# A change to a kernel

A Trainium2 kernel in Tile. Each change is traced through the code before it is run; then its result is given, and at the end why.

## The inputs

From the reference program:

~~~python
D_MODEL = 1024
BATCH = 1
SEQ = 512
DEPTH = 1
MIX_WIDTH = D_MODEL
DIFF_WIDTH = MIX_WIDTH // 2
MLA_WIDTH = MIX_WIDTH - DIFF_WIDTH
DIFF_HEADS = 4
DIFF_HEAD_DIM = DIFF_WIDTH // DIFF_HEADS // 2
DIFF_V_DIM = 2 * DIFF_HEAD_DIM
MLA_HEADS = 4
MLA_V_DIM = MLA_WIDTH // MLA_HEADS
MLA_NOPE_DIM = 128
MLA_ROPE_DIM = 64
MLA_QK_DIM = MLA_NOPE_DIM + MLA_ROPE_DIM
MLA_Q_RANK = 256
MLA_KV_RANK = 128
ROPE_THETA = 10000.0
DIFF_Q_COLS = DIFF_HEADS * 2 * DIFF_HEAD_DIM
DIFF_K_COLS = DIFF_HEADS * 2 * DIFF_HEAD_DIM
DIFF_V_COLS = DIFF_HEADS * DIFF_V_DIM
IN_SPLITS = (DIFF_Q_COLS, DIFF_K_COLS, DIFF_V_COLS, MLA_Q_RANK, MLA_KV_RANK, MLA_ROPE_DIM)
IN_WIDTH = sum(IN_SPLITS)
IN_OFFSETS = tuple(int(o) for o in np.cumsum(IN_SPLITS)[:-1])
N_EXPERTS = 32
TOP_K = 4
D_FF_EXPERT = D_MODEL
SWIGLU_LIMIT = 7.0
SWIGLU_ALPHA = 1.702
MOE_BLOCK = 128
Q_BLOCK = 128
LN_EPS = 1e-5
SUBLN_EPS = 1e-5
MLA_RMS_EPS = 1e-6
DN_ALPHA = (2.0 * DEPTH) ** 0.25
def setup_inputs(seed: int = 0) -> dict:
    key = jax.random.key(seed)
    ks = jax.random.split(key, 24)
    f32 = jnp.float32
    L, D, E, F = DEPTH, D_MODEL, N_EXPERTS, D_FF_EXPERT
    def nrm(k, shape, scale):
        return jax.random.normal(k, shape, f32) * scale
    return {
        "x": nrm(ks[0], (BATCH, SEQ, D), 1.0),
        "positions": jnp.broadcast_to(jnp.arange(SEQ, dtype=jnp.int32), (BATCH, SEQ)),
        "w_in": nrm(ks[1], (L, D, IN_WIDTH), D ** -0.5),
        "lambda_q1": nrm(ks[2], (L, DIFF_HEAD_DIM), 0.1),
        "lambda_k1": nrm(ks[3], (L, DIFF_HEAD_DIM), 0.1),
        "lambda_q2": nrm(ks[4], (L, DIFF_HEAD_DIM), 0.1),
        "lambda_k2": nrm(ks[5], (L, DIFF_HEAD_DIM), 0.1),
        "subln_g": 1.0 + nrm(ks[6], (L, DIFF_V_DIM), 0.02),
        "mla_q_norm_g": 1.0 + nrm(ks[7], (L, MLA_Q_RANK), 0.02),
        "w_uq": nrm(ks[8], (L, MLA_Q_RANK, MLA_HEADS * MLA_QK_DIM), MLA_Q_RANK ** -0.5),
        "mla_kv_norm_g": 1.0 + nrm(ks[9], (L, MLA_KV_RANK), 0.02),
        "w_ukv": nrm(ks[10], (L, MLA_KV_RANK, MLA_HEADS * (MLA_NOPE_DIM + MLA_V_DIM)), MLA_KV_RANK ** -0.5),
        "w_o": nrm(ks[11], (L, MIX_WIDTH, D), MIX_WIDTH ** -0.5 * DN_BETA),
        "ln1_g": 1.0 + nrm(ks[12], (L, D), 0.02),
        "ln1_b": nrm(ks[13], (L, D), 0.02),
        "w_router": nrm(ks[14], (L, D, E), D ** -0.5),
        "b_router": nrm(ks[15], (L, E), 0.01),
        "w_gate_up": nrm(ks[16], (L, E, D, 2 * F), D ** -0.5),
        "b_gate_up": nrm(ks[17], (L, E, 2 * F), 0.01),
        "w_down": nrm(ks[18], (L, E, F, D), F ** -0.5 * DN_BETA),
        "b_down": nrm(ks[19], (L, E, D), 0.01),
        "ln2_g": 1.0 + nrm(ks[20], (L, D), 0.02),
        "ln2_b": nrm(ks[21], (L, D), 0.02),
    }
def setup_inputs(seed=0):
    import zlib
    import numpy as np
    out = dict(_drawn_inputs(seed))
    spreads = {}
    factors = {'lambda_k2': 4.123,
     'subln_g': 15.747,
     'mla_q_norm_g': 8.0,
     'mla_kv_norm_g': 8.0,
     'b_router': 4.527,
     'b_gate_up': 8.0,
     'b_down': 8.0,
     'ln2_g': 8.728,
     'ln2_b': 8.118}
    for name, (base, spread) in spreads.items():
        noise = np.random.default_rng([zlib.crc32(name.encode()), seed]).standard_normal(out[name].shape)
        drawn = base * np.exp(spread * noise) if base else spread * noise
        out[name] = __import__('jax').numpy.asarray(drawn.astype(out[name].dtype))
    for name, factor in factors.items():
        out[name] = (out[name] * factor).astype(out[name].dtype)
    return out
~~~

## The kernel

This version passes the check below. Parts that the changes do not touch are left out, as marked.

~~~python
import math
from contextlib import ExitStack
import numpy as np
import concourse.bass as bass
import concourse.tile as tile
from concourse import mybir
F32 = mybir.dt.float32
F32R = mybir.dt.float32r
BF = mybir.dt.bfloat16
I32 = mybir.dt.int32
U32 = mybir.dt.uint32
AF = mybir.ActivationFunctionType
ALU = mybir.AluOpType
AX = mybir.AxisListType
PSUM = bass.MemoryType.PSUM
DRAM = bass.MemoryType.DRAM
P = 128
S = 512
D = 1024
NT = S // P
KD = D // P
E = 32
FF = 1024
TOPK = 4
# ... lines 25 to 28 left out
SUBLN_EPS = 1e-5
SW = 1.702
LIM = 7.0
# ... lines 32 to 47 stand in the diff
def _two_pi_parts():
    parts, rest = [], 2.0 * math.pi
    for _ in range(4):
        e = math.floor(math.log2(rest)) - 5
        c = math.floor(rest / 2.0 ** e) * 2.0 ** e
        parts.append(c)
# ... lines 54 to 56 left out
def constants():
    c = np.zeros((P, C_END), np.float32)
    def put(name, v):
        a, b = _cols[name]
        c[:len(v), a:b] = v
# ... lines 62 to 66 left out
    put("pc", np.where(p[:, None] // E == np.arange(NT)[None, :], p[:, None] % E, -1))
    put("pm", np.where(p[:, None] // (2 * E) == np.arange(2)[None, :], p[:, None] % E, -1))
    put("iota1", np.broadcast_to(p + 1.0, (P, P)))
    put("ut", p[:, None] < p[None, :])
    tok = p[:, None] + P * np.arange(NT)[None, :]
    v1, v2 = S - tok, TOPK * (S - tok)
    put("rh", np.stack([v1 // 128 * 128, v1 % 128, v2 // 256 * 256, v2 % 256 + 1], -1).reshape(P, 16))
# ... lines 74 to 105 stand in the diff
        while self.nc <= min(i, len(self.src) - 1):
            for _ in self.pieces(4 if self.nc == 0 else self.kn.parts):
                pass
        self.ahead()
    def pieces(self, pieces, in_ring=False):
        kn, i = self.kn, self.nc
# ... lines 112 to 123 stand in the diff
        self.at += 1
        self.conv_to(i + la)
# ... lines 126 to 131 stand in the diff
        self.la_conv, self.parts = 2, 1
        self.loop = True
    def tap(self, name, t):
# ... lines 135 to 142 left out
        self.slots[j] = pool.tile([P, 2048], dt, name=f"raw{j}", tag=f"raw{j}")
        return self.slots[j]
    def release(self, *tiles):
        for t in tiles:
            j, = [j for j, s in self.slots.items() if s is t]
            del self.slots[j]
            self.free.append(j)
    def release_all(self):
        self.slots, self.free = {}, list(range(self.nslots))
    def convert(self, t, a, n, in_ring):
        nc = self.nc
        if in_ring:
            self.limit = NRAW
            hi, lo = self.in_ring = self.raw_slot(F32R), self.raw_slot(F32R)
        else:
            hi = self.hp.tile([P, 2048], F32R, name="whi", tag="whi")
            lo = self.hp.tile([P, 2048], F32R, name="wlo", tag="wlo")
        w = a * n
        def step(j, pieces):
            js = slice(w * j // pieces, w * (j + 1) // pieces)
            nc.scalar.copy(hi[:, js], t[:, js])
            nc.vector.tensor_tensor(lo[:, js], t[:, js], hi[:, js].bitcast(F32), op=ALU.subtract)
        return (hi[:, :w].rearrange("p (a n) -> p a n", a=a), lo[:, :w].rearrange("p (a n) -> p a n", a=a)), step
    def mm3(self, out, l, r, start, stop):
        nc = self.nc
        nc.tensor.matmul(out, l[0], r[0], start=start, stop=False)
        nc.tensor.matmul(out, l[0], r[1], start=False, stop=False)
        nc.tensor.matmul(out, l[1], r[0], start=False, stop=stop)
    def split(self, dst, src, scale=None):
# ... lines 172 to 185 left out
    def tp(self, shape=(P, 512), dt=F32):
        return self.pt.tile(list(shape), dt, name="tp", tag="tp")
# ... lines 188 to 191 left out
        s2 = self.sin[:, t, None, 32:].to_broadcast([P, n, 32])
        b = self.work.tile([P, 512], F32, name="rope_b", tag="rope_b", bufs=1)
        bv = b[:, :n * 64].rearrange("p (n d) -> p n d", d=64)
        nc.vector.tensor_tensor(dst, src, c, op=ALU.mult)
# ... lines 196 to 198 left out
    def bcast(self, ap, n, off=0):
        return bass.AP(tensor=ap.tensor, offset=ap.offset + off, ap=[[0, P], [1, n]])
    def percol(self, ap, n):
        return bass.AP(tensor=ap.tensor, offset=ap.offset, ap=[[1, P], [P, n]])
    def setup(self, ctx):
        nc, tc, i = self.nc, self.tc, self.i
        self.cp = ctx.enter_context(tc.tile_pool(name="const", bufs=1))
        self.sm = ctx.enter_context(tc.tile_pool(name="small", bufs=2))
        self.hp = ctx.enter_context(tc.tile_pool(name="hilo", bufs=3))
        self.ring = ctx.enter_context(tc.tile_pool(name="ring", bufs=1))
        self.nslots = NRAW
        self.release_all()
        self.limit = 6
        self.dp = ctx.enter_context(tc.tile_pool(name="dram", bufs=1, space=DRAM))
        self.x1d = self.dp.tile([S, D], F32, name="x1d")
        self.yd = self.dp.tile([S * TOPK, D], F32, name="yd")
        self.st = Stream(self)
        w_in = i["w_in"][0]
        for c0, c1 in ((1536, 1984), (512, 1024), (0, 512), (1024, 1536)):
            for h in range(2):
                self.st.add(w_in[h * 512:(h + 1) * 512, c0:c1].rearrange("(a p) n -> p a n", p=P), 4, c1 - c0)
            if c0 == 512:
                self.st.add(i["w_uq"][0].rearrange("(a p) n -> p a n", p=P), 2, 768)
                self.st.add(i["w_ukv"][0].rearrange("(a p) n -> p a n", p=P), 1, 1024)
        w_o = i["w_o"][0]
# ... lines 224 to 235 stand in the diff
        tmp = self.tmp = self.hp.tile([P, 2048], F32, name="tmp", tag="wlo")
        nc.sync.dma_start(cst, i["consts"][:, :C_KEEP])
        nc.gpsimd.dma_start(tmp[:, :C_END - C_KEEP], i["consts"][:, C_KEEP:])
        self.c = {k: cst[:, a:b] if b <= C_KEEP else tmp[:, a - C_KEEP:b - C_KEEP] for k, (a, b) in _cols.items()}
        self.ident = self.c["ident"]
        self.pos_i = self.cp.tile([P, NT], I32, name="pos_i")
# ... lines 242 to 251 left out
    def sincos(self, wp):
        nc = self.nc
        pos = self.tmp[:, 904:904 + NT]
# ... lines 255 to 264 left out
        parts = _two_pi_parts()
# ... lines 266 to 318 left out
            xh = w.tile([P, KD, S], F32R, name="xh")
            xl = w.tile([P, KD, S], F32R, name="xl")
# ... lines 321 to 376 left out
            junk = w.tile([P, 256], BF, name="junk")
# ... lines 378 to 461 left out
    def attention(self):
        nc, tc, i = self.nc, self.tc, self.i
        with ExitStack() as cx:
# ... lines 465 to 513 left out
                    mx = self.sm.tile([P, 1], F32, name="mx", tag="mx", bufs=8)
# ... lines 515 to 553 left out
                        junk = w.tile([P, P], BF, name="junk", tag="junk")
# ... lines 555 to 639 left out
            def convert():
                while conv:
                    if next(conv[0], self) is not self:
                        return
                    conv.pop(0)
            done, started, ended, drain = [], [], 0, 0
# ... lines 646 to 648 left out
            for n, (unit, finished) in enumerate(PLAN):
# ... lines 650 to 667 left out
                if unit < 0:
# ... lines 669 to 671 left out
                    elif drain == 2:
# ... lines 673 to 703 left out
    def ln_apply(self, z, st, g, b):
        nc = self.nc
        mv, rs = st
        for n in range(2):
            ns = slice(n * 512, (n + 1) * 512)
# ... lines 709 to 715 left out
    def route_setup(self):
        nc = self.nc
        cp = self.cp
        self.utb = cp.tile([P, P], BF, name="utb")
        self.oneb = cp.tile([P, P], BF, name="oneb")
# ... lines 721 to 726 stand in the diff
        nc.gpsimd.tensor_copy(self.maskw[:, 384:], self.c["mask"])
        self.mhalf = cp.tile([P, 4], F32, name="mhalf")
        nc.gpsimd.memset(self.mhalf, -0.5)
        self.sel = cp.tile([P, NT, E], BF, name="sel")
        self.rk1 = cp.tile([P, NT, E], F32, name="rk1")
        self.gates = cp.tile([P, NT, TOPK], F32, name="gates")
        self.ixf = cp.tile([P, NT, TOPK], F32, name="ixf")
# ... lines 734 to 736 left out
    def route(self, q, ps, br):
        nc, sm = self.nc, self.sm
        lg = sm.tile([P, E], F32, name="lg", tag="lg")
        nc.vector.tensor_tensor(lg, ps[:, :E], br, op=ALU.add)
        mx = sm.tile([P, 8], F32, name="mx8", tag="mx8")
        ix = sm.tile([P, 8], U32, name="ix8", tag="ix8")
# ... lines 743 to 747 left out
            nc.vector.tensor_scalar(wk[:, k], self.c["iotae"], self.ixf[:, q, k:k + 1], float(k + 1),
                                    op0=ALU.is_equal, op1=ALU.mult)
# ... lines 750 to 753 left out
        self.top = mx
    def route2(self, q):
        nc, sm = self.nc, self.sm
        mx = self.top
        nm = sm.tile([P, 1], F32, name="nm", tag="nm")
        gs = sm.tile([P, 1], F32, name="gs", tag="gs")
# ... lines 760 to 768 left out
        ps = self.tp()
        before = sorted(range(NT), key=lambda t: ORDER.rindex(str(t)))
        before = before[:before.index(q)]
# ... lines 772 to 775 left out
    def build(self):
        nc, tc = self.nc, self.tc
        with ExitStack() as ctx:
# ... lines 779 to 787 left out
            self.me = ctx.enter_context(tc.tile_pool(name="me", bufs=1))
            self.xg = [self.me.tile([P, D], F32, name=f"xg{j}") for j in range(2)]
# ... lines 790 to 798 left out
    def moe(self, ctx):
        nc, tc, i = self.nc, self.tc, self.i
        mp = self.mp = ctx.enter_context(tc.tile_pool(name="moe", bufs=1))
        self.pa = ctx.enter_context(tc.tile_pool(name="pa", bufs=3, space=PSUM))
        self.pt = ctx.enter_context(tc.tile_pool(name="pt3", bufs=2, space=PSUM))
        self.biasr = mp.tile([P, 1536], F32R, name="biasr")
        self.v = mp.tile([P, E], F32, name="v")
        self.vi = mp.tile([1, E], I32, name="vi")
        self.oh = mp.tile([P, 2, E], F32, name="oh")
# ... lines 808 to 814 stand in the diff
        self.free.append(NRAW)
# ... lines 816 to 823 stand in the diff
                if b == 0 and k > 0:
                    next(perm, None)
                if b == 1 and k == 0:
                    for _ in perm:
                        pass
                    self.prep((2, 0))
# ... lines 830 to 886 stand in the diff
        if self.loop:
            self.overflow_loop()
        self.tap("yd", self.yd)
# ... lines 890 to 920 stand in the diff
        for t in range(NT):
            nc.vector.tensor_scalar(bd[:, t * E:(t + 1) * E], v, self.c["pc"][:, t:t + 1], None, op0=ALU.is_equal)
        yield
        ps = self.tp()
        for j in range(2):
            src = back if j == 1 else arrays[j].rearrange("p t e -> p (t e)")
            nc.tensor.transpose(ps[:, j * P:(j + 1) * P], src, self.ident)
# ... lines 928 to 930 left out
        ps = self.tp()
        for j in range(2):
            js = slice(j * P, (j + 1) * P)
# ... lines 934 to 937 left out
    def bias_load(self):
# ... lines 939 to 942 left out
        gu, dn = i["b_gate_up"][0], i["b_down"][0]
        self.braw = []
        for parts, tag in ((((0, gu[:, :FF]),), "s"), (((0, gu[:, FF:1536]), (1, gu[:, 1536:])), "u"),
                           (((1, dn),), "y")):
# ... lines 947 to 951 left out
    def bias_part(self, n):
# ... lines 953 to 955 left out
        for g, c, w in (((0, 0, 1024),), ((0, 1024, 512), (1, 0, 512)), ((1, 512, 1024),))[n]:
            rows, rest = slice(64 * g, 64 * g + 64), slice(64 * g + 32, 64 * g + 64)
            cs = slice(c, c + w)
            nc.scalar.copy(b[rows, cs], t[rows, :w])
            nc.gpsimd.tensor_tensor(b[rest, cs], t[rest, :w], b[rest, cs].bitcast(F32), op=ALU.subtract)
    def acc(self):
        return self.pa.tile([P, D], F32, name="acc", tag="acc")
    def prep(self, u):
        for t in range(NT):
            self.prep_tile(u, t)
    def prep_tile(self, u, t):
        nc = self.nc
        B = self.blk.setdefault(u, {})
# ... lines 969 to 978 stand in the diff
        for j in range(2):
            oh = B["oh"][j] if "oh" in B else self.oh[:, j, b:b + 1]
            B["sel"].append(self.mp.tile([P, P], F32R, name="selw", tag="selw", bufs=6))
            self.nc.vector.tensor_scalar(B["sel"][j], self.oneb, oh, None, op0=ALU.mult)
    def prep2(self, u):
        nc = self.nc
        B = self.blk[u]
        m = B["mk"] = B.pop("m")
        ps = self.tp()
        for t in range(NT):
            rh = B["rh"][:, t] if "rh" in B else self.rh[:, t, u[0]]
            nc.tensor.matmul(ps[:, :4], m[:, t], rh, start=t == 0, stop=t == NT - 1)
# ... lines 991 to 1009 stand in the diff
        gs = slice(4 * g, 4 * g + 4)
        hi, lo = dst[0][:, gs], dst[1][:, gs]
        tps = self.tp()
        for k in range(4):
            nc.tensor.transpose(tps[:, k * P:(k + 1) * P], src[:, k * P:(k + 1) * P], self.ident)
        v = tps.rearrange("p (k t) -> p k t", k=4)
        nc.scalar.activation(hi, v, AF.Copy, scale=1.0 if scale is None else scale)
        if scale is None:
            nc.vector.tensor_tensor(lo, v, hi.bitcast(F32), op=ALU.subtract)
        else:
            nc.vector.scalar_tensor_tensor(lo, v, scale, hi.bitcast(F32), op0=ALU.mult, op1=ALU.subtract)
# ... lines 1021 to 1181 stand in the diff
        for j in range(2):
            B["oh"].append(mp.tile([P, 1], F32, name="ohj", tag=f"ohj{j}"))
            nc.vector.tensor_scalar(B["oh"][j], self.c["pm"][:, j:j + 1], 0.0, oh[:, 2:3], op0=ALU.is_ge, op1=ALU.mult)
        self.ei = mp.tile([1, 1], I32, name="ei", tag="ei")
        nc.vector.tensor_copy(self.ei, oh[:1, 1:2])
        at = mp.tile([P, E], F32, name="oat", tag="oat")
        nc.vector.tensor_scalar(at, self.v, oh[:, 1:2], None, op0=ALU.is_equal)
        atb = at[:, None, :].to_broadcast([P, NT, E])
        tmp = mp.tile([P, NT, E], F32, name="otmp", tag="otmp")
        rk = B["rk"] = mp.tile([P, NT], F32, name="ork", tag="ork")
        nc.vector.tensor_tensor(tmp, self.rk1, atb, op=ALU.mult)
        self.reduce_add(rk, tmp)
        nc.vector.tensor_scalar(rk, rk, oh[:, 0:1], None, op0=ALU.subtract)
        rh = B["rh"] = mp.tile([P, NT, 4], BF, name="orh", tag="orh")
        nc.vector.tensor_copy(rh, self.c["rh"].rearrange("p (t c) -> p t c", t=NT))
        nc.vector.tensor_tensor(tmp, self.rh[:, :, :, 3], atb, op=ALU.mult)
        self.reduce_add(rh[:, :, 3], tmp)
# ... lines 1199 to 1201 left out
                                                  max_val=E - 1)
        return self.reg[b]
# ... lines 1204 to 1222 stand in the diff
        n = nc.values_load(self.nloop[:1, :1], min_val=0, max_val=NPAIR)
        keep = self.st
# ... lines 1225 to 1231 stand in the diff
            self.prep2(u)
            self.gather(u)
# ... lines 1234 to 1241 stand in the diff
            self.tail_again()
        self.st = keep
    def tail_gb(self, n):
        nc = self.nc
        if n == 0:
            gb = self.gb = self.spare(F32)
            self.lng2, self.lnb2 = gb[:, :D], gb[:, D:]
        ps = self.tp()
# ... lines 1250 to 1261 left out
        nc.vector.tensor_reduce(self.gw, gk, axis=AX.X, op=ALU.add)
# ... lines 1263 to 1275 left out
    def tail_more(self):
        yv = self.yd.rearrange("(t p k) d -> t p (k d)", p=P, k=TOPK)
        while len(self.ys) < 2 * NT and self.used < self.nslots:
            t, j = divmod(len(self.ys), 2)
            self.ys.append(self.raw_slot())
            self.nc.sync.dma_start(self.ys[-1], yv[t, :, j * 2 * D:(j + 1) * 2 * D])
    def tail(self, b):
        nc = self.nc
        B = self.blk[b, 0]
        one = self.one
        dg = self.dg
        mt = one[:, 1536:].rearrange("p (t s) -> p t s", t=NT)
        sm = self.sm
        mf = self.mp.tile([P, NT, P], F32, name="mf", tag="s")
        nc.gpsimd.tensor_copy(mf, B["mk"])
        ps = self.tp()
# ... lines 1292 to 1296 left out
        nc.vector.tensor_copy(tok[:, :1], B["idx"][:, 0:1])
        nc.vector.tensor_scalar(tok[:, :1], tok[:, :1], 1.0, None, op0=ALU.add)
        tok4 = sm.tile([P, NT], F32, name="tok4")
        nc.vector.tensor_scalar(tok4, self.c["kv"], -float(P), tok[:, :1], op0=ALU.mult, op1=ALU.add)
# ... lines 1301 to 1397 left out
~~~

## The check

Each version is built for the chip and then run in the instruction-level simulator with its race detector on. The run must end, and the outputs must be finite and agree with the reference within bounds. A version can fail by a data race, a semaphore race, a deadlock, NaN or inf, wrong values, a read of memory that it has not written, or a refusal by the build. The simulator fills memory that was never written with NaN and refuses most reads of bytes that still belong to an earlier tile. Tile gives a tile its slot at its first write; tiles of one tag take their slots in the order in which the code first writes them, while other ready work may be reordered; a deadlock over slots is found when the kernel is built.

## Change 1, to the kernel above

~~~diff
--- before.py
+++ after.py
@@ -32,16 +32,32 @@
 SILU_LIM = SW * LIM / (1.0 + math.exp(-SW * LIM))
 NEG = -3.0e38
 MAGIC = 12582912.0
-NPAIR = 3 * E
-DBL = (10, 21)
+NPAIR = 4 * E
 NRAW = 11
-ORDER = "03000000330333313221121111122222"
+KINDS = "HHTLHLHLLDLTHLHLHLLDLTHLHTHLHHLH"
+UNITS = {"D": "HL", "H": "H", "L": "L", "T": "T"}
+WAYS = {"H": 1, "L": 2, "T": 4}
+SLOTS = {k: P // w for k, w in WAYS.items()}
+CAP = {k: sum(SLOTS[u] for u in v) for k, v in UNITS.items()}
+assert len(KINDS) == E and KINDS[:2] == "HH" and KINDS[-1] == "H"
+assert all(set(KINDS[b - 2:b] + KINDS[b + 1:b + 3]) <= set("LT") for b in range(E) if KINDS[b] == "D")
+def units(b):
+    return [(b, j) for j in range(len(UNITS[KINDS[b]]) if b < E else 1)]
+def kind(u):
+    return UNITS[KINDS[u[0]]][u[1]] if u[0] < E else "H"
+def ways(u):
+    return WAYS[kind(u)]
+def halved(b):
+    ks = [kind(u) for u in units(b)]
+    return "H" in ks, ks != ["H"]
+ORDER = "03000000330333313221111121122222"
 FINISH = "00011021111111101220110211120110211"
 PLAN = [(int(ORDER[n]) if n < len(ORDER) else -1, int(c)) for n, c in enumerate(FINISH)]
 _cols = {}
 _n = 0
 for _name, _w in (("ident", P), ("pc", NT), ("pm", 2), ("rh", 16), ("e1", 34), ("dsel", P), ("off", 2),
-                  ("iotae", E), ("kv", TOPK), ("invf", 32), ("iota1", P), ("ut", P), ("mask", P)):
+                  ("iotae", E), ("kv", TOPK), ("part", 3), ("rankpos", E), ("cappos", E), ("keys", E), ("ec", 1),
+                  ("invf", 32), ("iota1", P), ("iotas", 2 * P), ("ut", P), ("mask", P)):
     _cols[_name] = (_n, _n + _w)
     _n += _w
 C_KEEP, C_END = _cols["invf"][0], _n
@@ -74,32 +90,37 @@
     q = np.arange(NPAIR)
     e1 = np.zeros((NPAIR, 34))
     e1[:, :E] = q[:, None] % E == np.arange(E)[None, :]
-    e1[:, 32] = P * (q // E + 1)
+    e1[:, 32] = P * (q // E)
     e1[:, 33] = q % E
     put("e1", e1)
     put("dsel", p[None, :] % E == q[:, None] % E)
     put("off", np.broadcast_to(np.array([S, S * TOPK]), (P, 2)))
     put("iotae", np.broadcast_to(np.arange(E), (P, E)))
+    put("iotas", np.broadcast_to(np.concatenate([p % 64, p % 32]) + 1.0, (P, 2 * P)))
+    put("part", p[:, None] // np.array([P, 64, 32]))
+    by_room = [0, 1] + sorted(range(2, E), key=lambda b: -CAP[KINDS[b]])
+    rank = np.zeros(E)
+    rank[by_room] = np.arange(E)
+    put("rankpos", np.broadcast_to(rank, (P, E)))
+    put("cappos", np.broadcast_to([CAP[k] for k in KINDS], (P, E)))
+    put("keys", np.broadcast_to(np.where(np.arange(E) < 2, 2.0 ** (21 - np.arange(E)), 0) + E - 1 - np.arange(E), (P, E)))
+    put("ec", np.where(p < E, p, 0)[:, None])
     put("kv", np.broadcast_to(np.arange(TOPK), (P, TOPK)))
     return c
 class Stream:
     def __init__(self, kn):
         self.kn, self.src, self.raw, self.cv = kn, [], {}, {}
         self.nd = self.nc = self.at = 0
-    def add(self, src, a, n):
-        self.src.append((src, a, n))
+    def add(self, src, a, n, use=(True, False)):
+        self.src.append((src, a, n, use))
     def ahead(self, most=None):
         kn = self.kn
         while self.nd < len(self.src) and kn.used < kn.limit and (most is None or self.nd <= most):
-            src, a, n = self.src[self.nd]
+            src, a, n, use = self.src[self.nd]
             t = kn.raw_slot()
             v = t[:, :a * n].rearrange("p (a n) -> p a n", a=a)
             src = src() if callable(src) else src
-            if isinstance(src, list):
-                for j, s in enumerate(src):
-                    kn.nc.sync.dma_start(v[:, j].rearrange("p (g m) -> p g m", g=2), s)
-            else:
-                kn.nc.sync.dma_start(v, src)
+            kn.nc.sync.dma_start(v, src)
             self.raw[self.nd] = (t, a, n)
             self.nd += 1
     def conv_to(self, i):
@@ -112,12 +133,18 @@
         self.ahead()
         self.nc += 1
         t, a, n = self.raw.pop(i)
-        self.cv[i], step = kn.convert(t, a, n, in_ring)
-        for j in range(pieces):
-            step(j, pieces)
-            if j < pieces - 1:
-                yield
-        kn.release(t)
+        split, whole = self.src[i][3]
+        parts = (None, None)
+        if split:
+            parts, step = kn.convert(t, a, n, in_ring)
+        self.cv[i] = (*parts, t[:, :a * n].rearrange("p (a n) -> p a n", a=a), t) if whole else parts
+        if split:
+            for j in range(pieces):
+                step(j, pieces)
+                if j < pieces - 1:
+                    yield
+        if not whole:
+            kn.release(t)
         self.ahead()
     def take(self, la=0):
         i = self.at
@@ -126,6 +153,10 @@
         return self.cv.pop(i)
     def next(self):
         return self.take(self.kn.la_conv)
+    def done(self, wc):
+        if len(wc) > 2:
+            self.kn.release(wc[3])
+            self.ahead()
 class Kernel:
     def __init__(self, tc, ins, out, dbg=None):
         self.tc, self.nc, self.i, self.out, self.dbg = tc, tc.nc, ins, out, dbg
@@ -224,12 +255,9 @@
         for h in range(4):
             self.st.add(w_o[h * 256:(h + 1) * 256].rearrange("(a p) n -> p a n", p=P), 2, 1024)
         self.blk, self.reg = {}, {}
-        self.phases = []
         for b in range(E):
-            self.phases += [(b, 0), (b, 1)] if b in DBL else [(b, None)]
-        for b, h in self.phases:
-            self.add_gu(self.st, b, h)
-            if h != 1 and b > 0:
+            self.add_gu(self.st, b)
+            if b > 0:
                 self.add_d(self.st, b - 1)
         self.add_d(self.st, E - 1)
         cst = self.cp.tile([P, C_KEEP], F32, name="cst")
@@ -721,6 +749,9 @@
         self.iob = cp.tile([P, P], BF, name="iob")
         nc.gpsimd.tensor_copy(self.utb, self.c["ut"])
         nc.gpsimd.tensor_copy(self.iob, self.c["iota1"])
+        iobs = cp.tile([P, 2 * P], BF, name="iobs")
+        nc.gpsimd.tensor_copy(iobs, self.c["iotas"])
+        self.iow = {1: self.iob, 2: iobs[:, :P], 4: iobs[:, P:]}
         nc.gpsimd.memset(self.oneb, 1.0)
         self.maskw = cp.tile([P, 512], BF, name="maskw")
         nc.gpsimd.memset(self.maskw[:, :384], 0.0)
@@ -808,7 +839,6 @@
         nc.gpsimd.tensor_copy(self.v, self.c["iotae"])
         for j in range(2):
             nc.gpsimd.tensor_scalar(self.oh[:, j], self.v, self.c["pm"][:, j:j + 1], None, op0=ALU.is_equal)
-        phases = self.phases
         self.load_xT((0, 0))
         self.bias_load()
         self.nslots += 1
@@ -816,8 +846,7 @@
         self.limit = self.nslots
         self.parts = 2
         perm, over = self.permute(), self.overflow_setup()
-        for i, (b, h) in enumerate(phases):
-            after = phases[i + 1] if i + 1 < len(phases) else (None, None)
+        for b in range(E):
             def between(k):
                 if b == 0 and k in (2, 4, 6):
                     self.bias_part(k // 2 - 1)
@@ -830,57 +859,34 @@
                 if b == 1 and k == 2:
                     self.prep2((2, 0))
                     self.gather((2, 0))
-                if k == 1 and h != 1:
+                if k == 1:
                     self.prep_sel(b)
-                if b > 0 and h != 1 and b + 2 < E:
-                    if k == (3 if b == 1 else 1):
-                        self.prep((b + 2, 0))
-                    if k == (5 if b == 1 else 4):
-                        self.prep2((b + 2, 0))
-                        self.gather((b + 2, 0))
-                    if k == 5 and b + 2 in DBL:
-                        self.prep((b + 2, 1))
-                    if k == 6 and b + 2 in DBL:
-                        self.prep2((b + 2, 1))
-                        self.gather((b + 2, 1))
-                if k == 3:
-                    if h == 1:
-                        self.load_aT_half(b, 0)
-                    elif b > 0:
-                        (self.load_aT_half if b - 1 in DBL else self.load_aT)(b - 1, 1)
-                if k == 5 and h == 1:
-                    self.load_xT((b + 1, 0), True)
+                if b > 0 and b + 2 < E:
+                    for u in units(b + 2):
+                        if k == ((5 if u[1] else 3 if b == 1 else 1)):
+                            self.prep(u)
+                        if k == ((6 if u[1] else 5 if b == 1 else 4)):
+                            self.prep2(u)
+                            self.gather(u)
+                if k == 3 and b > 0:
+                    self.load_aT(b - 1)
                 if b == E - 1 and k > 3:
                     self.tail_gb(k - 4)
                 if k > 4 and b > 1:
                     next(over, None)
-            if b + 2 in DBL or b == E - 2:
+            if b == E - 2:
                 self.limit -= 1
-            if after[1] == 0:
-                self.limit -= 1
-            if h == 0:
-                self.limit -= 2
-            if h is None:
-                self.gu(b, between)
-                self.swiglu(b)
-            else:
-                self.gu_half(b, h, between)
-                self.swiglu_half(b, h)
-            if "xs" in self.blk[b, 0]:
-                self.release(self.blk[b, 0]["xs"])
-            if h == 1:
-                self.release(self.blk[b, 1]["xs"])
-            if h != 1 and after[0] is not None:
-                if after[1] != 1:
-                    self.load_xT((after[0], 0))
-            if h != 1 and b > 0:
-                def within(k):
-                    if k == 2 and after[1] == 0:
-                        self.load_xT((after[0], 1), True)
-                self.down(b - 1, within)
+            self.gu(b, between)
+            for u in units(b):
+                self.swiglu(u)
+            if b + 1 < E:
+                for u in units(b + 1):
+                    self.load_xT(u)
+            if b > 0:
+                self.down(b - 1)
                 self.y_out(b - 1)
         b = E - 1
-        self.load_aT(b, 1)
+        self.load_aT(b)
         self.tail_load()
         self.down(b)
         self.tail(b)
@@ -890,31 +896,37 @@
     def permute(self):
         nc, mp = self.nc, self.mp
         y = mp.tile([P, D], F32, name="y", tag="y", bufs=2)
-        cc, a, bd = y[:, :E], y[:, E:2 * E], y[:, P:2 * P]
+        bd = y[:, P:2 * P]
         flat, back = y[:, 256:512], y[:, 512:640]
+        cc, key, gt, mt, junk = (y[:, 640 + E * j:640 + E * (j + 1)] for j in range(5))
+        col = mp.tile([P, 4], F32, name="pcol")
+        self.cnt, kcol, rank, cap = (col[:, j:j + 1] for j in range(4))
+        self.first = mp.tile([P, 2], F32, name="first")
         arrays = (self.rk1, self.rh[:, :, :, 3])
         nc.gpsimd.tensor_copy(back.rearrange("p (t e) -> p t e", t=NT), arrays[1])
         ps = self.tp()
         for t in range(NT):
             nc.tensor.matmul(ps[:, :E], self.oneb, self.sel[:, t], start=t == 0, stop=t == NT - 1)
         yield
-        sm = self.sm
-        mx = sm.tile([P, 8], F32, name="mx8", tag="mx8")
-        ix = sm.tile([P, 8], U32, name="ix8", tag="ix8")
+        own = self.c["e1"][:, :E]
+        def pick(out, row):
+            nc.vector.scalar_tensor_tensor(junk, row, 1.0, own, op0=ALU.mult, op1=ALU.mult, accum_out=out)
         nc.vector.tensor_copy(cc, ps[:, :E])
-        nc.vector.memset(cc[:, :2], -1.0)
-        nc.vector.max(mx, cc)
-        nc.vector.max_index(ix, mx, cc)
-        top = self.heavy = mp.tile([P, 2], F32, name="heavy")
-        nc.vector.tensor_copy(top, ix[:, :2])
+        nc.vector.scalar_tensor_tensor(key, cc, float(E), self.c["keys"], op0=ALU.mult, op1=ALU.add)
+        pick(self.cnt, cc)
+        pick(kcol, key)
+        nc.vector.tensor_scalar(gt, key, kcol, None, op0=ALU.is_gt)
+        nc.vector.tensor_reduce(rank, gt, axis=AX.X, op=ALU.add)
+        nc.vector.tensor_scalar(mt, self.c["rankpos"], rank, None, op0=ALU.is_equal)
         yield
-        d = sm.tile([P, 1], F32, name="pmd")
+        ps = self.tp()
+        nc.tensor.matmul(ps[:, :E], self.c["ec"].to_broadcast([P, P]), mt, start=True, stop=True)
+        nc.vector.scalar_tensor_tensor(junk, mt, 1.0, self.c["cappos"], op0=ALU.mult, op1=ALU.mult, accum_out=cap)
+        nc.vector.tensor_tensor(self.first[:, :1], cap, self.c["e1"][:, 32:33], op=ALU.add)
+        nc.vector.tensor_copy(self.first[:, 1:], self.c["e1"][:, 33:34])
+        yield
         v = self.v
-        for j, pos in enumerate(DBL):
-            nc.vector.tensor_scalar(a, v, top[:, j:j + 1], None, op0=ALU.is_equal)
-            nc.vector.scalar_tensor_tensor(a, self.c["iotae"], float(pos), a, op0=ALU.is_equal, op1=ALU.subtract)
-            nc.vector.tensor_tensor(d, top[:, j:j + 1], v[:, pos:pos + 1], op=ALU.subtract)
-            nc.vector.scalar_tensor_tensor(v, a, d, v, op0=ALU.mult, op1=ALU.add)
+        nc.vector.tensor_copy(v, ps[:, :E])
         nc.vector.tensor_copy(self.vi, v[:1])
         for j in range(2):
             nc.vector.tensor_scalar(self.oh[:, j], v, self.c["pm"][:, j:j + 1], None, op0=ALU.is_equal)
@@ -969,10 +981,12 @@
         if "m" not in B:
             B["m"] = self.me.tile([P, NT, P], BF, name="m", tag="m", bufs=2)
         col = B["rk"][:, t:t + 1] if "rk" in B else self.rk1[:, t, u[0]:u[0] + 1]
+        io = self.iow[ways(u)]
         if u[1]:
-            nc.vector.tensor_scalar(B["m"][:, t], self.iob, float(P), col, op0=ALU.add, op1=ALU.is_equal)
+            nc.vector.tensor_scalar(B["m"][:, t], io, float(SLOTS[kind((u[0], 0))]), col, op0=ALU.add,
+                                    op1=ALU.is_equal)
         else:
-            nc.vector.tensor_scalar(B["m"][:, t], self.iob, col, None, op0=ALU.is_equal)
+            nc.vector.tensor_scalar(B["m"][:, t], io, col, None, op0=ALU.is_equal)
     def prep_sel(self, b):
         B = self.blk[b, 0]
         B["sel"] = []
@@ -991,19 +1005,25 @@
         v = self.me.tile([P, 2], F32, name="lv", tag="lv")
         nc.vector.tensor_reduce(v, ps[:, :4].rearrange("p (a b) -> p a b", a=2), axis=AX.X, op=ALU.add)
         B["idx"] = self.me.tile([P, 2], I32, name="idx", tag="idx", bufs=6)
-        nc.vector.tensor_tensor(B["idx"], self.c["off"], v, op=ALU.subtract)
+        n = ways(u)
+        if n > 1:
+            nc.vector.tensor_tensor(v, self.c["off"], v, op=ALU.subtract)
+            part = self.c["part"][:, n // 2:n // 2 + 1].to_broadcast([P, 2])
+            nc.vector.scalar_tensor_tensor(B["idx"], v, float(n), part, op0=ALU.mult, op1=ALU.add)
+        else:
+            nc.vector.tensor_tensor(B["idx"], self.c["off"], v, op=ALU.subtract)
+    @staticmethod
+    def rows(d, n):
+        return d.rearrange("s (a n) -> (s a) n", a=n) if n > 1 else d
     def gather(self, u):
         nc = self.nc
         B = self.blk[u]
-        if u[1]:
-            B["gs"] = self.spare(F32)
-        B["xg"] = B["gs"][:, :D] if u[1] else self.xg[u[0] % 2]
+        n = ways(u)
+        B["xg"] = self.xg[(u[0] + 1) % 2][:, 512:] if u[1] else self.xg[u[0] % 2][:, :D // n]
         nc.gpsimd.indirect_dma_start(
-            out=B["xg"], out_offset=None, in_=self.x1d,
-            in_offset=bass.IndirectOffsetOnAxis(ap=B["idx"][:, 0:1], axis=0), bounds_check=S - 1, oob_is_err=False)
-    def pair(self, tag, slot=None):
-        if slot is not None:
-            return tuple(slot[:, j * D:(j + 1) * D].rearrange("p (k t) -> p k t", k=KD) for j in range(2))
+            out=B["xg"], out_offset=None, in_=self.rows(self.x1d, n),
+            in_offset=bass.IndirectOffsetOnAxis(ap=B["idx"][:, 0:1], axis=0), bounds_check=n * S - 1, oob_is_err=False)
+    def pair(self, tag):
         return tuple(self.mp.tile([P, KD, P], F32R, name=tag + c, tag=tag + c) for c in "hl")
     def to_T(self, dst, g, src, scale=None):
         nc = self.nc
@@ -1021,161 +1041,161 @@
     def spare(self, dt=F32R):
         self.limit += 1
         return self.raw_slot(dt)
-    def load_xT(self, u, spare=False):
+    def operand(self, u, tag, src, scale=None):
+        n = ways(u)
+        if n == 1:
+            t = self.pair(tag)
+            for g in range(2):
+                self.to_T(t, g, src[:, g * 512:(g + 1) * 512], scale)
+            return t
+        nc, w = self.nc, D // n
+        t = self.mp.tile([P, w // P, n, P // n], F32, name=tag + "s", tag={"xT": "aTl", "aT": "xTl"}[tag] if u[1] else tag + "h")
+        tps = self.tp()
+        for k in range(w // P):
+            nc.tensor.transpose(tps[:, k * P:(k + 1) * P], src[:, k * P:(k + 1) * P], self.ident)
+        nc.scalar.activation(t, tps[:, :w].rearrange("p (k h s) -> p k h s", k=w // P, h=n), AF.Copy,
+                             scale=1.0 if scale is None else scale)
+        return t
+    def load_xT(self, u):
         B = self.blk[u]
-        if spare:
-            B["xs"] = self.spare()
-        B["xT"] = self.pair("xT", B.get("xs"))
-        for g in range(2):
-            self.to_T(B["xT"], g, B["xg"][:, g * 512:(g + 1) * 512])
-        if u[1]:
-            self.release(B["gs"])
-    def load_aT(self, b, _):
-        B = self.blk[b, 0]
-        B["aT"] = self.pair("aT")
-        for g in range(2):
-            self.to_T(B["aT"], g, B["a"][:, g * 512:(g + 1) * 512], 1.0 / SW)
-    def load_aT_half(self, b, h):
-        for j in range(2):
-            B = self.blk[b, j]
-            if h == 0:
-                if j:
-                    B["as"] = self.spare()
-                B["aT"] = self.pair("aT", B.get("as"))
-            self.to_T(B["aT"], h, B["a"], 1.0 / SW)
+        B["xT"] = self.operand(u, "xT", B["xg"])
+    def load_aT(self, b):
+        for u in units(b):
+            B = self.blk[u]
+            B["aT"] = self.operand(u, "aT", B["a"], 1.0 / SW)
     def mm_bias(self, o, b, c, start, stop):
         j, c = divmod(c, 1536)
         self.nc.tensor.matmul(o, self.blk[b, 0]["sel"][j], self.biasr[:, c:c + 512], start=start, stop=stop)
+    def mm_parts(self, u, o, lT, rs, start, stop):
+        n = P // ways(u)
+        for i, r in enumerate(rs):
+            self.nc.tensor.matmul(o[n * i:n * i + n], lT, r, start=start, stop=stop)
+    def bias_parts(self, u, o, cs, w, start, stop):
+        n = P // ways(u)
+        for i, c in enumerate(cs):
+            j, c = divmod(c, 1536)
+            self.nc.tensor.matmul(o[n * i:n * i + n], self.blk[u[0], 0]["sel"][j].bitcast(F32)[:, :n],
+                                  self.biasr.bitcast(F32)[:, c:c + w], start=start, stop=stop)
     def gu(self, b, between):
-        B = self.blk[b, 0]
-        B["g"] = [self.acc(), self.acc()]
-        xh, xl = B["xT"]
+        for u in units(b):
+            self.blk[u]["g"] = [self.acc() for _ in range(2 if ways(u) == 1 else 1)]
         for k in range(KD):
             between(k)
-            wh, wl = self.st.next()
-            for h in range(2):
+            wc = self.st.next()
+            last = k == KD - 1
+            for u in units(b):
+                B, n = self.blk[u], ways(u)
+                if n == 1:
+                    (xh, xl), (wh, wl) = B["xT"], wc[:2]
+                    for h in range(2):
+                        for g in range(2):
+                            c = g * FF + h * 512
+                            o = B["g"][h][:, g * 512:(g + 1) * 512]
+                            self.mm3(o, (xh[:, k], xl[:, k]), (wh[:, 0, c:c + 512], wl[:, 0, c:c + 512]), k == 0,
+                                     False)
+                            if last:
+                                self.mm_bias(o, b, c, False, True)
+                    continue
+                lT, acc, w = B["xT"][:, k % (KD // n), k // (KD // n)], B["g"][0], FF // n
+                wg = wc[2][:, 0].rearrange("p (g q m) -> p g q m", g=2, q=n)
+                if n == 4:
+                    self.mm_parts(u, acc[:, :512].rearrange("p (g m) -> p g m", g=2), lT,
+                                  [wg[:, :, i] for i in range(n)], k == 0, False)
                 for g in range(2):
-                    c = g * FF + h * 512
-                    o = B["g"][h][:, g * 512:(g + 1) * 512]
-                    self.mm3(o, (xh[:, k], xl[:, k]), (wh[:, 0, c:c + 512], wl[:, 0, c:c + 512]), k == 0, False)
-                    if k == KD - 1:
-                        self.mm_bias(o, b, c, False, True)
-    def gu_half(self, b, h, between):
-        Bs = [self.blk[b, j] for j in range(2)]
-        for B in Bs:
-            B["g"] = self.acc()
-        for q in range(KD // 2):
-            between(2 * q)
-            between(2 * q + 1)
-            wh, wl = self.st.next()
-            for B in Bs:
-                xh, xl = B["xT"]
+                    gs = slice(g * w, (g + 1) * w)
+                    if n == 2:
+                        self.mm_parts(u, acc[:, gs], lT, [wg[:, g, i] for i in range(n)], k == 0, False)
+                    if last:
+                        self.bias_parts(u, acc[:, gs], [g * FF + i * w for i in range(n)], w, False, True)
+            self.st.done(wc)
+    def act(self, ps, s, u, w=512):
+        nc = self.nc
+        nc.scalar.activation(s, ps[:, :w], AF.Silu, scale=SW)
+        nc.vector.tensor_scalar(u, ps[:, w:2 * w], LIM + 1.0, 1.0 - LIM, op0=ALU.min, op1=ALU.max)
+        nc.vector.scalar_tensor_tensor(u, s, SILU_LIM, u, op0=ALU.min, op1=ALU.mult)
+    def swiglu(self, u):
+        B, n = self.blk[u], ways(u)
+        if u[1]:
+            s = self.mp.tile([P, FF // n], F32, name="s2", tag="s")
+            a = self.mp.tile([P, FF // n], F32, name="u2", tag="aTl")
+        else:
+            s, a = (self.mp.tile([P, FF], F32, name=t, tag=t) for t in "su")
+        w = FF // n if n > 1 else 512
+        for j, acc in enumerate(B["g"]):
+            js = slice(j * w, (j + 1) * w)
+            self.act(acc, s[:, js], a[:, js], w)
+        B["a"] = a[:, :FF // n]
+    def down(self, b):
+        for u in units(b):
+            B, n = self.blk[u], ways(u)
+            w = D // n
+            B["d"] = self.acc()[:, :w]
+            if n == 1:
+                for j in range(2):
+                    self.mm_bias(B["d"][:, j * 512:(j + 1) * 512], b, 2 * FF + j * 512, True, False)
+            else:
+                self.bias_parts(u, B["d"], [2 * FF + i * w for i in range(n)], w, True, False)
+        for q in range(4):
+            wc = self.st.next()
+            if b == E - 1:
+                self.tail_more()
+            for u in units(b):
+                B, n = self.blk[u], ways(u)
                 for j in range(2):
                     k = 2 * q + j
-                    for g in range(2):
-                        gs = slice(g * 512, (g + 1) * 512)
-                        o = B["g"][:, gs]
-                        self.mm3(o, (xh[:, k], xl[:, k]), (wh[:, j, gs], wl[:, j, gs]), k == 0, False)
-                        if k == KD - 1:
-                            self.mm_bias(o, b, g * FF + h * 512, False, True)
-    def act(self, ps, s, u):
-        nc = self.nc
-        nc.scalar.activation(s, ps[:, :512], AF.Silu, scale=SW)
-        nc.vector.tensor_scalar(u, ps[:, 512:], LIM + 1.0, 1.0 - LIM, op0=ALU.min, op1=ALU.max)
-        nc.vector.scalar_tensor_tensor(u, s, SILU_LIM, u, op0=ALU.min, op1=ALU.mult)
-    def act_tiles(self):
-        return [self.mp.tile([P, FF], F32, name=n, tag=n) for n in ("s", "u")]
-    def swiglu(self, b):
-        B = self.blk[b, 0]
-        s, u = self.act_tiles()
-        B["a"] = u
-        for n in range(2):
-            ns = slice(n * 512, (n + 1) * 512)
-            self.act(B["g"][n], s[:, ns], u[:, ns])
-    def swiglu_half(self, b, h):
-        s, u = self.act_tiles()
-        for j in range(2):
-            B = self.blk[b, j]
-            ns = slice(j * 512, (j + 1) * 512)
-            B["a"] = u[:, ns]
-            self.act(B["g"], s[:, ns], u[:, ns])
-    def down(self, b, within=None):
-        nc = self.nc
-        Bs = [self.blk[b, j] for j in range(2) if (b, j) in self.blk]
-        for B in Bs:
-            B["d"] = self.acc()
-            for n in range(2):
-                self.mm_bias(B["d"][:, n * 512:(n + 1) * 512], b, 2 * FF + n * 512, True, False)
-        for h in range(4):
-            if within:
-                within(h)
-            wh, wl = self.st.next()
-            if b == E - 1:
-                self.tail_more()
-            for B in Bs:
-                ah, al = B["aT"]
-                for j in range(2):
-                    k = 2 * h + j
-                    for n in range(2):
-                        ns = slice(n * 512, (n + 1) * 512)
-                        self.mm3(B["d"][:, ns], (ah[:, k], al[:, k]), (wh[:, j, ns], wl[:, j, ns]), False,
-                                 k == KD - 1)
-        if "as" in Bs[-1]:
-            self.release(Bs[-1]["as"])
+                    if n == 1:
+                        (ah, al), (wh, wl) = B["aT"], wc[:2]
+                        for i in range(2):
+                            ns = slice(i * 512, (i + 1) * 512)
+                            self.mm3(B["d"][:, ns], (ah[:, k], al[:, k]), (wh[:, j, ns], wl[:, j, ns]), False,
+                                     k == KD - 1)
+                    else:
+                        w = D // n
+                        self.mm_parts(u, B["d"], B["aT"][:, k % (KD // n), k // (KD // n)],
+                                      [wc[2][:, j, i * w:(i + 1) * w] for i in range(n)], False, k == KD - 1)
+            self.st.done(wc)
     def y_out(self, b):
         nc = self.nc
-        for u in [(b, j) for j in range(2) if (b, j) in self.blk]:
+        for u in units(b):
             B = self.blk.pop(u)
-            y = self.mp.tile([P, D], F32, name="y", tag="y", bufs=2)
+            y = self.mp.tile([P, D], F32, name="y", tag="y", bufs=2)[:, :D // ways(u)]
             nc.scalar.copy(y, B["d"])
-            self.scatter(y, B)
-    def scatter(self, y, B):
+            self.scatter(y, B, ways(u))
+    def scatter(self, y, B, n=1):
         self.nc.gpsimd.indirect_dma_start(
-            out=self.yd, out_offset=bass.IndirectOffsetOnAxis(ap=B["idx"][:, 1:2], axis=0), in_=y, in_offset=None,
-            bounds_check=S * TOPK - 1, oob_is_err=False)
+            out=self.rows(self.yd, n), out_offset=bass.IndirectOffsetOnAxis(ap=B["idx"][:, 1:2], axis=0), in_=y,
+            in_offset=None, bounds_check=n * S * TOPK - 1, oob_is_err=False)
     def overflow_setup(self):
         nc, mp = self.nc, self.mp
-        e1 = self.c["e1"][:NPAIR]
-        ps = self.tp()
-        for t in range(NT):
-            nc.tensor.matmul(ps[:, :E], self.oneb, self.sel[:, t], start=t == 0, stop=t == NT - 1)
-        yield
-        junk = mp.tile([P, E], F32, name="oj", tag="oj")
-        cnt = mp.tile([P, 1], F32, name="ocnt", tag="ocnt")
-        nc.vector.scalar_tensor_tensor(junk[:NPAIR], ps[:NPAIR, :E], 1.0, e1[:, :E], op0=ALU.mult, op1=ALU.mult,
-                                       accum_out=cnt[:NPAIR])
         f = mp.tile([P, 1], F32, name="of", tag="of")
         fb = mp.tile([P, 1], BF, name="ofb", tag="ofb")
-        nc.vector.tensor_tensor(f[:NPAIR], cnt[:NPAIR], e1[:, 32:33], op=ALU.is_gt)
-        for j in range(2):
-            nc.vector.tensor_tensor(cnt, self.c["pc"][:, :1], self.heavy[:, j:j + 1], op=ALU.not_equal)
-            nc.vector.tensor_tensor(f[:NPAIR], f[:NPAIR], cnt[:NPAIR], op=ALU.mult)
-        nc.vector.tensor_copy(fb[:NPAIR], f[:NPAIR])
+        nc.vector.tensor_tensor(f, self.cnt, self.first[:, :1], op=ALU.is_gt)
+        nc.vector.tensor_copy(fb, f)
         yield
         ps = self.tp()
-        nc.tensor.matmul(ps[:, :1], self.oneb[:NPAIR], fb[:NPAIR], start=True, stop=True)
-        nc.tensor.matmul(ps[:NPAIR, 1:2], self.utb[:NPAIR, :NPAIR], fb[:NPAIR], start=True, stop=True)
+        nc.tensor.matmul(ps[:, :1], self.oneb, fb, start=True, stop=True)
+        nc.tensor.matmul(ps[:, 1:2], self.utb, fb, start=True, stop=True)
         self.posf = mp.tile([P, 1], F32, name="posf")
-        nc.vector.scalar_tensor_tensor(self.posf[:NPAIR], ps[:NPAIR, 1:2], 1.0, f[:NPAIR], op0=ALU.add, op1=ALU.mult)
+        nc.vector.scalar_tensor_tensor(self.posf, ps[:, 1:2], 1.0, f, op0=ALU.add, op1=ALU.mult)
         self.cj = mp.tile([P, 1], F32, name="cj")
         nc.vector.memset(self.cj, 1.0)
         self.nloop = mp.tile([1, 1], I32, name="nloop")
         nc.vector.tensor_copy(self.nloop, ps[:1, :1])
         yield
         self.dselb = mp.tile([P, P], BF, name="dselb")
-        nc.vector.tensor_copy(self.dselb[:NPAIR], self.c["dsel"][:NPAIR])
+        nc.vector.tensor_copy(self.dselb, self.c["dsel"])
     def overflow(self, j):
         nc, mp = self.nc, self.mp
         B = self.blk[E, 0] = {}
         o = mp.tile([P, 1], BF, name="oo", tag="oo")
         of = mp.tile([P, 1], F32, name="oof", tag="oof")
-        nc.vector.tensor_scalar(of[:NPAIR], self.posf[:NPAIR], j, None, op0=ALU.is_equal)
-        nc.vector.tensor_copy(o[:NPAIR], of[:NPAIR])
+        nc.vector.tensor_scalar(of, self.posf, j, None, op0=ALU.is_equal)
+        nc.vector.tensor_copy(o, of)
         r = mp.tile([P, 2], BF, name="orr", tag="orr")
-        nc.vector.tensor_scalar(r[:NPAIR], self.c["e1"][:NPAIR, 32:], of[:NPAIR], None, op0=ALU.mult)
+        nc.vector.tensor_scalar(r, self.first, of, None, op0=ALU.mult)
         ps = self.tp()
-        nc.tensor.matmul(ps[:, :2], self.oneb[:NPAIR], r[:NPAIR], start=True, stop=True)
-        nc.tensor.matmul(ps[:, 2:3], self.dselb[:NPAIR], o[:NPAIR], start=True, stop=True)
+        nc.tensor.matmul(ps[:, :2], self.oneb, r, start=True, stop=True)
+        nc.tensor.matmul(ps[:, 2:3], self.dselb, o, start=True, stop=True)
         oh = mp.tile([P, 3], F32, name="oh", tag="oh")
         nc.vector.tensor_copy(oh, ps[:, :3])
         B["oh"] = []
@@ -1204,19 +1224,14 @@
     def at(self, name, b):
         w = self.i[name][0]
         return w[b:b + 1] if b < 2 else w[bass.ds(self.expert_reg(b), 1)]
-    def add_gu(self, st, b, h=None):
-        if h is None:
-            for k in range(KD):
-                st.add(lambda k=k: self.at("w_gate_up", b)[:, k * P:(k + 1) * P].rearrange("a p n -> p a n"), 1, 2 * FF)
-        else:
-            for q in range(KD // 2):
-                st.add(lambda q=q: [self.at("w_gate_up", b)[:, k * P:(k + 1) * P]
-                                    .rearrange("o p (g m) -> p (o g) m", g=2)[:, :, h * 512:(h + 1) * 512]
-                                    for k in (2 * q, 2 * q + 1)], 2, 1024)
+    def add_gu(self, st, b):
+        for k in range(KD):
+            st.add(lambda k=k: self.at("w_gate_up", b)[:, k * P:(k + 1) * P].rearrange("a p n -> p a n"), 1, 2 * FF,
+                   halved(b))
     def add_d(self, st, b):
         for h in range(4):
             st.add(lambda h=h: self.at("w_down", b)[:, h * 256:(h + 1) * 256]
-                   .rearrange("o (a p) n -> p (o a) n", p=P), 2, D)
+                   .rearrange("o (a p) n -> p (o a) n", p=P), 2, D, halved(b))
     def overflow_loop(self):
         nc, tc = self.nc, self.tc
         b, u = E, (E, 0)
@@ -1225,7 +1240,7 @@
         self.release_all()
         with tc.For_i(0, n, 1):
             self.st = Stream(self)
-            self.overflow(self.cj[:NPAIR])
+            self.overflow(self.cj)
             self.add_gu(self.st, b)
             self.add_d(self.st, b)
             self.prep(u)
@@ -1234,8 +1249,8 @@
             self.load_xT(u)
             self.prep_sel(b)
             self.gu(b, lambda k: None)
-            self.swiglu(b)
-            self.load_aT(b, 1)
+            self.swiglu(u)
+            self.load_aT(b)
             self.down(b)
             self.y_out(b)
             nc.vector.tensor_scalar(self.cj, self.cj, 1.0, None, op0=ALU.add)
~~~

### Trace

1. Hunks in order.
   - Constants: `DBL` becomes the string `KINDS` with `UNITS/WAYS/SLOTS/CAP`; `NPAIR` goes from 96 to 128; there are new const columns `part, rankpos, cappos, keys, ec` (kept) and `iotas` (in `tmp`).
   - Stream: entries carry `use=(split, whole)`; a raw slot may now be kept until `done`.
   - `setup`: `phases` is removed, each block gets one stream of gate/up chunks and one of down chunks.
   - `route_setup`: `iobs`, `iow`.
   - `moe` loop: one trip per block, `prep/prep2/gather` per unit, the loop itself lowers `limit` only at E-2.
   - `permute`: experts are ranked by count and matched to positions.
   - `prep_tile/prep2/gather`: iota, index and DRAM row view depend on `ways(u)`; a second unit gathers into the other `xg`, columns 512 up.
   - `operand`, `load_xT`, `load_aT`: packed transposes; the second unit borrows tags `aTl` and `xTl`.
   - `gu`, `swiglu`, `down`, `y_out`: column-tiled matmuls into PSUM partition ranges; the second unit's `u2` takes tag `aTl`.
   - Overflow: uses `self.cnt`, `self.first`, all 128 partitions.

2. Constants. `KINDS` has 10+10+12 = 32 letters; D stands at 9 and 19. Around 9 are `LL` and `LT`; around 19 `LL` and `LT`. The last letter is H, so all asserts hold. `CAP`: H 128, L 64, T 32, D 192. `e1` has `NPAIR`=128 rows, equal to P. `tmp` holds 32+128+256+128+128 = 672 columns, within its 2048. Closed.

3. Packed layout, L (n=2). `iotas` gives partition p slot p%64; `part[:, 1]` gives p//64. `B["idx"]` becomes tok*2+part, a row of the "(s a) n" view. An empty slot gives 512*2+part, beyond `bounds_check=n * S - 1`=1023, so it is skipped. T: `n // 2`=2 selects p//32. Closed.

4. Transposes and matmuls, L. `t` is [P,4,2,64]; `t[:, k, h, s]` holds feature h*512+k*128+row of slot s. The reader takes `[:, k % 4, k // 4]`, so chunk 5 reads (1,1), features 640 up. This agrees. Output parts land at partitions 0 and 64; for T at 0, 32, 64, 96.
   Does a later `start=True` erase another part? The Trainium skill's PSUM page makes the zero region one bank times the quadrants written, and parts are in different quadrants. For T one matmul covers both g halves (2x256 columns, one bank), so g does not start twice. For L each g has its own bank. Biases use `start=False` in `gu`, and `True` first in `down`. All of these matmuls use all 128 rows, so no row tiles mix. Closed.

5. `act` for T: ScalarE reads columns 0:256 and VectorE 256:512 of one bank. Is that a collision? Both reads are of one PSUM tile, and Tile serializes two engines on one bank of a tensor. Closed.

6. Stream. A whole-only chunk yields `(None, None, view, t)`; `done` releases `t` via `wc[3]`, the same object that `slots` holds. H-only chunks give a 2-tuple and `done` does nothing. With `la_conv`=2 about three raw slots are pinned, out of about 12. D chunks have both uses, and `gu` unpacks `wc[:2]` for H and `wc[2]` for L. Closed.

7. `permute`. Experts 0 and 1 get keys above 2^20, hence ranks 0 and 1; the others get distinct keys count*32+31-e. `mt` marks the position with that rank, and the `ec` matmul returns the expert at each position. Scratch ends at column 800 of 1024. `first` values such as 192+384=576 are exact in bf16. `self.cnt` is written in `permute`, which drains at b=1, k=0, before `overflow_setup` starts at b=2. Closed.

8. `xg` sharing. For D at 9, unit (9,1) gathers at b=7, k=6 into `xg[0][:, 512:]`. Block 8 (L) uses `xg[0][:, :512]` and block 10 (L) the same. Disjoint. Whether `xg` is cleared initially is in lines left out.

9. Borrowed tags, block 9, pool `moe` with `bufs=1`, one slot per tag. Users of `aTl`, in code order of first write:
   - end of trip 8: `load_xT` of (9,1) writes the packed operand, tag `{"xT": "aTl", ...}`; it is read by `gu(9)`.
   - end of trip 9: `swiglu((9,1))` writes `u2`, `tag="aTl"`; `B["a"]` is that tile.
   - trip 10, k=3: `load_aT(9)`.

   Blocks 7, 8, 10 and 11 are L or T and use only `aTh`, so they do not interfere. The remaining question is the order inside `load_aT(9)` itself.

10. `for u in units(b)` gives (9,0) first. Its kind is H, so `operand` runs `t = self.pair(tag)`, which makes `aTh` and `aTl`. `to_T` g=0:
    - `tps` A is filled by four transposes;
    - ScalarE writes `hi` from A;
    - VectorE's `tensor_tensor`/`scalar_tensor_tensor(lo, v, scale, ...)` is the first write of the new `aTl`.

    That write needs the slot held by `u2`. When is `u2` released? After its last accessor, and that is `nc.tensor.transpose(tps[:, k * P:(k + 1) * P], src[:, ...])` in `operand((9,1), ...)`, which the code places after (9,0).

11. Could the scheduler move those transposes ahead as ready work? Their target is a fresh `tps`, tag `tp`, from `self.pt`, opened in `moe` with `bufs=2`. The tag's first writes come in code order: A (g=0), B (g=1), then C for (9,1). A is released only after its `lo` read, and B likewise. With A and B holding both slots, C cannot be given one until A is freed. The chain:
    - A's `lo` waits for slot `aTl`;
    - `aTl` waits for `u2`'s release;
    - `u2` waits for the transposes into C;
    - C waits for A's slot.

    The cycle closes on itself. No reordering breaks it, since C must follow A and B in the tag. No other tile can lend a slot: `mp` has one buffer for `aTl`.

12. Does the other borrowed tag repeat this? (9,1)'s `aT` goes to `xTl`, last held by (9,0)'s x low part, whose readers finished in `gu(9)`; block 10 is L and uses `xTh` only. No cycle there. `s2` reuses `s` after the first `act` calls have read it. `load_xT(9)` writes (9,0) to `xTh`/`xTl` and (9,1) to `aTl`, whose previous holder was an H block consumed earlier. Only `load_aT` is at fault.

13. Could the build refuse earlier? Operands are F32 with at most 512 columns, output starts are 0/32/64/96, and the bias operands are bitcast to F32 on both sides. The gather and scatter views are contiguous. Const growth is small (about 0.4 KiB plus 0.5 KiB of `iobs`) and the space total cannot be formed from the printed lines. No printed operand is illegal.

14. Ranking: the cycle of step 11 is met at the first D block (9) on any schedule and is found when slots are given out at build, before any numeric result. The unseen initial state of `xg` is only a possibility. The forecast is a slot deadlock: `u2` in `aTl` is still to be read when (9,0)'s low half claims `aTl`, with both `tp` slots taken.

Verdict before the run: it deadlocks (chance of passing: 4 in 100).

### Result

The version deadlocked.

~~~text
DeadlockException: Deadlock detected!
Tile tp_4947 (needed by I-4948, InstMatmult from kernel.py::1055) is waiting for a slot of tag 'tp' (without tag= or offset=, a tile's tag is its name) of pool 'pt3' (bufs=2); all of that tag's slots are held by tp_4932, tp_4939.
Tile aTl_4931 (needed by I-4938, InstTensorScalarPtr from kernel.py::1040) is waiting for a slot of tag 'aTl' (without tag= or offset=, a tile's tag is its name) of pool 'moe' (bufs=1); all of that tag's slots are held by u2_4850.
Tile raw3_4957 (needed by I-4958, InstDMACopy from kernel.py::123) is waiting for a slot of tag 'raw3' (without tag= or offset=, a tile's tag is its name) of pool 'ring' (bufs=1); all of that tag's slots are held by raw3_4734.
If the tiles on a line above must be live at the same time, raise bufs= for their tag or give some of them another tag.
  line 1409, in kernel: with tile.TileContext(nc) as tc:
~~~

## Trying a fix

Steps 10 and 11 found it: `aTl_4931` waits for `u2_4850`, whose remaining reader writes `tp_4947` behind `tp_4932` and `tp_4939`. The `raw3` line follows from it. The repair must transpose `u2` before `aTl` is claimed; reversing the units in `load_aT` needs no extra buffer.

~~~diff
--- before.py
+++ after.py
@@ -1061,5 +1061,5 @@
         B["xT"] = self.operand(u, "xT", B["xg"])
     def load_aT(self, b):
-        for u in units(b):
+        for u in reversed(units(b)):
             B = self.blk[u]
             B["aT"] = self.operand(u, "aT", B["a"], 1.0 / SW)
~~~

With (9,1) first, `u2` is transposed into a `tp` tile and copied to `xTl`, whose holder was last read in `gu(9)`; then `aTl` is free for (9,0). Blocks 10 and 11, and likewise 20 and 21, take only `xTh`, so `xTl` stays untouched until `down`. Block 19 is cured alike. No space is added. The packed arithmetic, the race detector and the unseen initial state of `xg` have not been exercised yet, and remain the main risk. Chance of passing: 76 in 100.

The patched version stopped with an error in the simulator.

~~~text
RuntimeError: I-3272: start=False matmul into acc_3144 outside an open accumulation group in that PSUM bank (none started, already stopped, or the data belongs to another group): missing start=True?
~~~

### A second try, on top of the first

The slot deadlock is gone; a fault it hid now shows, which step 4 passed over. The message refuses a `start=False` matmul, I-3272, into `acc_3144`. For a T unit, the first being block 2, `mm_parts` opens one group per quadrant over both g halves, 2x256 columns of one bank. At k=7 `bias_parts` runs for g=0 with `stop=True` and closes those groups; its g=1 call then adds to stopped ones. L has a bank per g, and `down` starts and stops over equal columns, so neither repeats it. One bias matmul per part cannot cover both halves, since parts 2 and 3 take their up columns from the other `sel`. The repair adds both biases unstopped first and lets the last full-width weight matmul stop each group.

~~~diff
--- before.py
+++ after.py
@@ -1099,7 +1099,4 @@
                 lT, acc, w = B["xT"][:, k % (KD // n), k // (KD // n)], B["g"][0], FF // n
                 wg = wc[2][:, 0].rearrange("p (g q m) -> p g q m", g=2, q=n)
-                if n == 4:
-                    self.mm_parts(u, acc[:, :512].rearrange("p (g m) -> p g m", g=2), lT,
-                                  [wg[:, :, i] for i in range(n)], k == 0, False)
                 for g in range(2):
                     gs = slice(g * w, (g + 1) * w)
@@ -1107,5 +1104,8 @@
                         self.mm_parts(u, acc[:, gs], lT, [wg[:, g, i] for i in range(n)], k == 0, False)
                     if last:
-                        self.bias_parts(u, acc[:, gs], [g * FF + i * w for i in range(n)], w, False, True)
+                        self.bias_parts(u, acc[:, gs], [g * FF + i * w for i in range(n)], w, False, n == 2)
+                if n == 4:
+                    self.mm_parts(u, acc[:, :512].rearrange("p (g m) -> p g m", g=2), lT,
+                                  [wg[:, :, i] for i in range(n)], k == 0, last)
             self.st.done(wc)
     def act(self, ps, s, u, w=512):
~~~

Each T group now starts at k=0 and stops at k=7 over the same 512 columns, with both bias adds inside it; only the order of fp32 sums changes. No tile or slot is added. The remaining risk lies in what has not yet run: the L and D blocks, the packed index arithmetic, the overflow loop and the final comparison. The traced layouts agree, so passing is likelier than not. Chance of passing: 77 in 100.

The patched version passed the check.

The run confirms both cures in the simulator; the patched version was not run on a chip, where the Trainium skill's PSUM page gives the last-matmul flag no observable effect, so the second patch only quiets the check: by that page's rule the g=1 bias would have been added there without it. That block 2 raised it is a reading of `KINDS`; the message names no block. Nothing of the change is given up, only the order changes: (9,0)'s transposes now follow (9,1)'s. The first try's "must" is too strong: a tag of its own for `u2` would also break the cycle, at the cost of space. The second try's list of what had not run is too wide: if block 2 raised the error, its packed gather index had already run, though nothing had yet compared its values.

## Why change 1 failed

Deciding rules: tiles of one tag are first written in code order, stated with the check, and a slot frees only after its holder's last accessor, the language's release rule. The second fault rests on the simulator's own message: after a group's stop, a `start=False` matmul into it is refused. Before the change the activation tile took tag `u`, not `aTl`, and each `gu` bias closed a group in a bank of its own.

On a chip. The build stops while the instructions are being ordered, so no program exists and nothing reaches a chip.

The trace in hindsight. Steps 9 to 11 decided the deadlock. One slip there: step 9's "one slot per tag" is too wide, since `selw` asks for `bufs=6` and `y` for `bufs=2`; `aTl` does have one. Step 4 asked whether a T bank is started twice, but not whether it is stopped before its last add, and closed too early. Step 6's "about three raw slots are pinned, out of about 12" is an estimate (the 12 follows from `NRAW = 11` and `self.nslots += 1`). Step 8's initial state of `xg` rests on left-out lines. The layouts of steps 3 and 4 and the ranking of step 7 were run to the end and compared in the last patched version, which passed.

To carry over. When a change lets a tile borrow a slot of another tag, list the next first write in code order that needs the slot and check that the borrower's last read does not need a slot, here `tp`, held by work waiting on that write. For the simulator's check, see also that no matmul adds to an accumulation group after its stop, above all where one group spans several column ranges of a bank.
